# A change to a kernel

A Trainium2 kernel in Tile for eight cores. Each change is traced through the code before it is run; then its result is given, and at the end why.

## The inputs

From the reference program:

~~~python
D_MODEL = 1024
BATCH = 1
SEQ = 256
DEPTH = 1
N_HEADS = 8
HEAD_DIM = 64
ATTN_WIDTH = N_HEADS * HEAD_DIM
CONV_WIDTH = D_MODEL // 2
CONV_KERNEL = 31
MOBA_BLOCK = 256
MOBA_TOPK = 3
Q_CHUNK = 64
D_FF = 4 * D_MODEL
EPS = 1e-6
IN_COLS = 3 * ATTN_WIDTH + 2 * CONV_WIDTH + 2 * D_MODEL
kernel_name = "hybrid_moba_conformer_conv_block"
_drawn_inputs = setup_float32
def setup_float32(seed: int = 0) -> dict:
    key = jax.random.key(0)
    ks = jax.random.split(key, 20)
    n = jax.random.normal
    f = jnp.float32
    return {
        "x": n(ks[0], (BATCH, SEQ, D_MODEL), f),
        "g_mix": 1.0 + 0.02 * n(ks[1], (DEPTH, D_MODEL), f),
        "w_in": n(ks[2], (DEPTH, D_MODEL, IN_COLS), f) * D_MODEL ** -0.5,
        "b_glu": 0.02 * n(ks[3], (DEPTH, 2 * CONV_WIDTH), f),
        "w_dw": n(ks[4], (DEPTH, CONV_KERNEL, CONV_WIDTH), f) * CONV_KERNEL ** -0.5,
        "b_dw": 0.02 * n(ks[5], (DEPTH, CONV_WIDTH), f),
        "ln_g": 1.0 + 0.02 * n(ks[6], (DEPTH, CONV_WIDTH), f),
        "ln_b": 0.02 * n(ks[7], (DEPTH, CONV_WIDTH), f),
        "w_conv_pw": n(ks[8], (DEPTH, CONV_WIDTH, D_MODEL), f) * CONV_WIDTH ** -0.5,
        "b_conv_pw": 0.02 * n(ks[9], (DEPTH, D_MODEL), f),
        "w_attn_up": n(ks[10], (DEPTH, ATTN_WIDTH, D_MODEL), f) * ATTN_WIDTH ** -0.5,
        "w_out": n(ks[11], (DEPTH, D_MODEL, D_MODEL), f) * D_MODEL ** -0.5,
        "g_ffn": 1.0 + 0.02 * n(ks[12], (DEPTH, D_MODEL), f),
        "w_ff1": n(ks[13], (DEPTH, D_MODEL, D_FF), f) * D_MODEL ** -0.5,
        "w_ff2": n(ks[14], (DEPTH, D_FF, D_MODEL), f) * D_FF ** -0.5,
        "g_final": 1.0 + 0.02 * n(ks[15], (D_MODEL,), f),
    }
def setup_float32(seed=0):
    import zlib
    import numpy as np
    out = dict(_drawn_inputs(seed))
    spreads = {}
    factors = {'g_mix': 6.01,
     'b_glu': 8.0,
     'b_dw': 12.966,
     'ln_g': 26.14,
     'ln_b': 26.5,
     'b_conv_pw': 18.977,
     'g_ffn': 8.832,
     'g_final': 8.102}
    for name, (base, spread) in spreads.items():
        noise = np.random.default_rng([zlib.crc32(name.encode()), seed]).standard_normal(out[name].shape)
        drawn = base * np.exp(spread * noise) if base else spread * noise
        out[name] = __import__('jax').numpy.asarray(drawn.astype(out[name].dtype))
    for name, factor in factors.items():
        out[name] = (out[name] * factor).astype(out[name].dtype)
    return out
def setup_inputs():
    return {k: jnp.asarray(v).astype(jnp.bfloat16) for k, v in setup_float32(0).items()}
~~~

## The kernel

This version passes the check below.

~~~python
import concourse.bass as bass
from concourse import mybir
ALL = ("core_a", "core_b", "hbm")
A = mybir.AluOpType
F = mybir.ActivationFunctionType
E = mybir.EngineType
BF = mybir.dt.bfloat16
F32 = mybir.dt.float32
I32 = mybir.dt.int32
X = mybir.AxisListType.X
EPS = 1e-6
def input_shard_spec():
    return {
        "w_dw": (None, None, ALL),
        "b_dw": (None, ALL),
        "w_conv_pw": (None, None, ALL),
        "b_conv_pw": (None, ALL),
        "w_attn_up": (None, None, ALL),
        "w_out": (None, None, ALL),
        "g_ffn": (None, ALL),
        "w_ff1": (None, None, ALL),
        "w_ff2": (None, ALL, None),
    }
def kernel(tc, ins, outs):
    nc = tc.nc
    out = outs[0]
    v, s, g, pe, sp = nc.vector, nc.scalar, nc.gpsimd, nc.tensor, nc.sync
    G = [list(range(8))]
    with tc.sbuf_pool(name="sb", bufs=1) as P, tc.psum_pool(name="ps", bufs=7) as PP, tc.psum_pool(name="pw", bufs=1) as PW:
        def T(shape, dt=BF, name=None):
            return P.tile(shape, dt, name=name)
        def ps(shape, dt=F32):
            return PP.tile(shape, dt, name="bank", tag="bank")
        H = range(2)
        zmsg = [T([128, 38], I32, name=f"zmsg{t}") for t in H]
        zall = [T([128, 8, 38], I32, name=f"zall{t}") for t in H]
        omsg = [T([64, 128], name=f"omsg{t}") for t in H]
        oall = [T([128, 4, 128], name=f"oall{t}") for t in H]
        mmsg = [T([128, 128], name=f"mmsg{t}") for t in H]
        mall = [T([128, 8, 128], name=f"mall{t}") for t in H]
        xmsg = [T([128, 128], name=f"xmsg{t}") for t in H]
        xall = [T([128, 8, 128], name=f"xall{t}") for t in H]
        rmsg = T([128, 2, 128], name="rmsg")
        rall = T([128, 2, 128], name="rall")
        smsg = T([128, 2], I32, name="smsg")
        sall = T([128, 8, 2], I32, name="sall")
        part = [[T([128, 512], name=f"part{t}{n}") for n in H] for t in H]
        yall = [[T([128, 512], name=f"yall{t}{n}") for n in H] for t in H]
        fmsg = [T([64, 256], name=f"fmsg{t}") for t in H]
        fall = [T([64, 8, 256], name=f"fall{t}") for t in H]
        shared = zall + oall + mall + xall + [rall, sall] + yall[0] + yall[1] + fall
        x_sb = T([128, 2, 1024], name="x_sb")
        xin = ins["x"][0].rearrange("(t p) f -> p t f", p=128)
        w_in = ins["w_in"][0]
        wag = T([128, 8, 2, 64], name="wag")
        wqk = T([128, 8, 2, 64], name="wqk")
        wv = T([128, 8, 64], name="wv")
        wga = T([128, 8, 128], name="wga")
        wgc = T([128, 8, 128], name="wgc")
        prow = T([32, 128], name="prow")
        gmix = T([128, 8], name="gmix")
        gB = T([128, 512], name="gB")
        brow = T([128, 832], name="brow")
        wup = T([128, 4, 128], name="wup")
        wcv = T([128, 4, 128], name="wcv")
        wo = T([128, 8, 128], name="wo")
        xmy = T([128, 2, 128], name="xmy")
        w1 = T([128, 8, 512], name="w1")
        w2 = T([128, 4, 1024], name="w2")
        gfin = T([64, 256], name="gfin")
        warm_ps = PW.tile([128, 128], F32, name="warm")
        ones = T([128, 128], name="ones")
        ident = T([128, 128], name="ident")
        mask = T([128, 128], name="mask")
        def warm(n):
            for _ in range(n):
                pe.matmul(warm_ps[:], lhsT=ones[:], rhs=ones[:], start=True, stop=True)
        with tc.manual_schedule(engines={E.PE, E.Activation, E.DVE, E.Pool, E.SP}), \
                tc.collective(replica_groups=G, shared_outs=[a[:] for a in shared], sems=16) as cc:
            sm = list(cc.sems)
            s.dma_start(out=x_sb[:, 0], in_=xin[:, 0])
            s.dma_start(out=x_sb[:, 1], in_=xin[:, 1])
            pid = sp.partition_id()
            def cols(dst, c0, n):
                return sp.dma_start(out=dst, in_=w_in[:, bass.ds(pid * n + c0, n)].rearrange("(p j) d -> p j d", j=8))
            v.memset(ones[:], 1.0)
            v.memset(brow[:], 0.0)
            v.memset(ident[:], 0.0)
            v.memset(prow[:], 0.0)
            g.affine_select(out=ident[:], in_=ident[:], compare_op=A.not_equal, fill=1.0, base=0, pattern=[[-1, 128]], channel_multiplier=1)
            sp.dma_start(out=gmix[:], in_=ins["g_mix"][0].rearrange("(p j) -> p j", j=8))
            cols(wag[:, :, 0], 1536, 64)
            cols(wag[:, :, 1], 2048, 64)
            wdw = ins["w_dw"][0]
            g.dma_start(out=prow[0:15, :], in_=wdw[0:30, :].rearrange("(j two) c -> j (two c)", two=2))
            g.dma_start(out=prow[15:16, 0:64], in_=wdw[30:31, :])
            g.dma_start(out=prow[17:18, :], in_=ins["g_ffn"][0:1, :])
            bgl = ins["b_glu"].rearrange("o (s n) -> o s n", s=2)
            sp.dma_start(out=brow[0:1, 704:832].rearrange("o (s d) -> o s d", s=2), in_=bgl[:, :, bass.ds(pid * 64, 64)])
            sp.dma_start(out=prow[16:17, :].rearrange("o (s d) -> o s d", s=2), in_=bgl[:, :, bass.ds(pid * 64, 64)])
            cols(wqk[:, :, 0], 0, 64)
            cols(wqk[:, :, 1], 512, 64)
            cols(wv[:], 1024, 64)
            cols(wga[:], 2560, 128)
            sp.dma_start(out=brow[0:1, 0:64], in_=ins["b_dw"][0:1, :])
            sp.dma_start(out=brow[0:1, 64:192], in_=ins["b_conv_pw"][0:1, :])
            sp.dma_start(out=brow[0:1, 192:704], in_=ins["ln_b"][0:1, :])
            sp.dma_start(out=gB[:], in_=ins["ln_g"][0].unsqueeze(0).to_broadcast([128, 512]))
            cols(wgc[:], 3584, 128)
            sp.dma_start(out=wup[:], in_=ins["w_attn_up"][0].rearrange("(p c) n -> p c n", c=4))
            sp.dma_start(out=wcv[:], in_=ins["w_conv_pw"][0].rearrange("(p c) n -> p c n", c=4))
            sp.dma_start(out=wo[:], in_=ins["w_out"][0].rearrange("(p j) n -> p j n", j=8))
            sp.dma_start(out=xmy[:], in_=ins["x"][0].rearrange("(t p) f -> p t f", p=128)[:, :, bass.ds(pid * 128, 128)])
            w1v = ins["w_ff1"][0].rearrange("(p j) n -> p j n", j=8)
            w2v = ins["w_ff2"][0].rearrange("(m p) n -> p m n", p=128)
            def after(load, ins):
                tc.add_manual_dep(load.ins, ins.ins.name, mybir.DependencyInfo(mybir.DependencyClass.Sync, mybir.DependencyReason.DATA))
            def ld_w1(ins, *ii):
                for i in ii:
                    after(sp.dma_start(out=w1[:, 2 * i:2 * i + 2], in_=w1v[:, 2 * i:2 * i + 2]), ins)
            def ld_w2(ins, *ii):
                for i in ii:
                    after(sp.dma_start(out=w2[:, i], in_=w2v[:, i]), ins)
            def ld_gfin(ins):
                after(sp.dma_start(out=gfin[:], in_=ins_gf), ins)
            ins_gf = ins["g_final"].rearrange("(q f) -> q f", q=4).unsqueeze(0).to_broadcast([16, 4, 256])
            warm(42)
            zz = T([128, 288], name="zz")
            nhalf = T([128, 1], F32, name="nhalf")
            tiny = T([1, 1], F32, name="tiny")
            v.memset(nhalf[:], -0.5)
            v.memset(mask[:], 0.0)
            g.affine_select(out=mask[:], in_=mask[:], compare_op=A.is_ge, fill=-1e30, base=0, pattern=[[-1, 128]], channel_multiplier=1)
            s.activation(tiny[:], nhalf[0:1, :], F.Tanh)
            v.memset(zz[:], 0.0)
            ident2 = T([128, 128], name="ident2")
            i2 = T([128, 64], name="i2")
            half = T([128, 128], name="half")
            v.memset(half[:], 0.5)
            v.tensor_scalar(ident2[:], ident[:], 2.0, None, op0=A.mult)
            v.tensor_copy(i2[0:64], ident[0:64, 0:64])
            v.tensor_copy(i2[64:128], ident[64:128, 64:128])
            B = T([128, 16], F32, name="B")
            b4 = T([64, 16], F32, name="b4")
            selq = T([128, 4, 64], name="selq")
            rsel = T([128, 2, 64], name="rsel")
            bsum = T([64, 64], F32, name="bsum")
            rpad = T([128, 2, 384], name="rpad")
            def sel_consts():
                v.memset(selq[:], 0.0)
                v.tensor_reduce(B[:], ident[:].rearrange("k (r p) -> k p r", r=8), axis=X, op=A.add)
                for q in range(4):
                    v.tensor_copy(selq[:, q].rearrange("k (p q) -> k q p", q=4)[:, q], B[:])
                for h in H:
                    v.tensor_copy(rsel[:, h].rearrange("k (p q) -> k q p", q=4), ident[:].rearrange("k (q h p) -> k h q p", q=4, h=2)[:, h])
                v.tensor_reduce(b4[:], ident[0:64, 0:64].rearrange("k (p q) -> k p q", q=4), axis=X, op=A.add)
                v.tensor_copy(bsum[:].rearrange("k (p q) -> k p q", q=4), b4[:].unsqueeze(2).to_broadcast([64, 16, 4]))
            xT = T([128, 8, 256], name="xT")
            junk = T([128, 512], name="junk")
            junk2 = T([128, 512], F32, name="junk2")
            ms = T([128, 2, 2], F32, name="ms")
            mse = T([128, 2], F32, name="mse")
            r = T([128, 2], F32, name="r")
            dr = T([128, 2, 128], name="dr")
            gmixf = T([128, 8], F32, name="gmixf")
            hcol = T([128, 32], F32, name="hcol")
            wd = T([128, 16, 64], name="wd")
            def sq(t):
                s.activation(junk[:], x_sb[:, t, 0:512], F.Square, scale=1.0 / 32, accum_out=ms[:, t, 0:1])
                v.tensor_tensor_reduce(out=junk2[:], in0=x_sb[:, t, 512:1024], in1=x_sb[:, t, 512:1024], scale=1.0 / 1024, scalar=0.0, op0=A.mult, op1=A.add, accum_out=ms[:, t, 1:2])
            def rstd(t):
                v.tensor_scalar(mse[:, t:t + 1], ms[:, t, 0:1], ms[:, t, 1:2], EPS, op0=A.add, op1=A.add)
                g.tensor_tensor(r[:, t:t + 1], mse[:, t:t + 1], nhalf[:, 0:1], op=A.pow)
            pb, pa, pc = [None, None], [None, None], [None, None]
            def xt_mm(t):
                pc[t], pb[t], pa[t] = ps([128, 128]), ps([128, 3, 128]), ps([128, 4, 128])
                xv = x_sb[:, t].rearrange("p (f j) -> p j f", j=8)
                pe.matmul(pc[t][:], lhsT=xv[:, 4], rhs=dr[:, t], start=True, stop=True)
                for j in range(3):
                    pe.matmul(pb[t][:, j], lhsT=xv[:, 5 + j], rhs=dr[:, t], start=True, stop=True)
                for j in range(4):
                    pe.matmul(pa[t][:, j], lhsT=xv[:, j], rhs=dr[:, t], start=True, stop=True)
            def mkdr(t):
                v.tensor_scalar(dr[:, t], ident[:], r[:, t:t + 1], None, op0=A.mult)
            def ev4(t):
                ts = slice(t * 128, t * 128 + 128)
                for j in range(1, 4):
                    s.activation(xT[:, 4 + j, ts], pb[t][:, j - 1], F.Copy, scale=gmixf[:, 4 + j:5 + j])
                v.tensor_scalar(xT[:, 4, ts], pc[t][:], gmixf[:, 4:5], None, op0=A.mult)
            def evA(t):
                ts = slice(t * 128, t * 128 + 128)
                v.tensor_tensor(xT[:, 0:4, ts], pa[t][:], gmixf[:, 0:4].unsqueeze(2).to_broadcast([128, 4, 128]), op=A.mult)
            sq(0)
            rstd(0)
            sq(1)
            mkdr(0)
            rstd(1)
            v.tensor_copy(gmixf[:], gmix[:])
            xt_mm(0)
            pt = ps([128, 32], BF)
            pe.transpose(pt[:], prow[:], ident[0:32, 0:32])
            warm(10)
            ev4(0)
            mkdr(1)
            evA(0)
            s.activation(hcol[:], pt[:], F.Copy, scale=0.5)
            for h in H:
                hs = slice(8 * h, 8 * h + 8)
                g.tensor_tensor(wd[:, hs], i2[:].unsqueeze(1).to_broadcast([128, 8, 64]), hcol[:, hs].unsqueeze(2).to_broadcast([128, 8, 64]), op=A.mult)
            xt_mm(1)
            ev4(1)
            evA(1)
            KO = (4, 5, 6, 7, 0, 1, 2, 3)
            def proj(dst, w, t, swap=False, start=True):
                for i, j in enumerate(KO):
                    xs = xT[:, j, t * 128:t * 128 + 128]
                    if swap:
                        pe.matmul(dst, lhsT=xs, rhs=w(j), start=start and (i == 0), stop=(i == 7))
                    else:
                        pe.matmul(dst, lhsT=w(j), rhs=xs, start=start and (i == 0), stop=(i == 7))
            thg = T([64, 256], name="thg")
            qT = T([64, 256], name="qT")
            kT = T([64, 256], name="kT")
            vv = T([128, 2, 64], name="vv")
            pags, pqks, pzs, pvs, psss, ppts, pos = ([None, None] for _ in range(7))
            def pag(t):
                pags[t] = ps([128, 128])
                pe.matmul(pags[t][:], lhsT=brow[:, 704:832], rhs=ones[:], start=True, stop=False)
                proj(pags[t][:], lambda j: wag[:, j].rearrange("p a d -> p (a d)"), t, start=False)
            def glu_act(t):
                s.activation(thg[:, t * 128:t * 128 + 128], pags[t][64:128], F.Tanh, scale=0.5)
            def glu(t):
                ts = slice(t * 128, t * 128 + 128)
                v.scalar_tensor_tensor(zz[0:64, 30 + t * 128:158 + t * 128], thg[:, ts], 1.0, pags[t][0:64], op0=A.add, op1=A.mult)
                v.scalar_tensor_tensor(zz[64:128, 29 + t * 128:157 + t * 128], thg[:, ts], 1.0, pags[t][0:64], op0=A.add, op1=A.mult)
            def qk(t):
                pqks[t] = ps([128, 128])
                proj(pqks[t][:], lambda j: wqk[:, j].rearrange("p a d -> p (a d)"), t)
            def qev(t):
                s.activation(qT[:, t * 128:t * 128 + 128], pqks[t][0:64], F.Copy, scale=0.125)
            def kev(t):
                v.tensor_copy(kT[:, t * 128:t * 128 + 128], pqks[t][64:128])
            def conv(t):
                pzs[t] = pz = ps([128, 64])
                pe.matmul(pz[:], lhsT=ones[:], rhs=brow[:, 0:64], start=True, stop=False)
                for j in range(16):
                    pe.matmul(pz[:], lhsT=zz[:, t * 128 + 2 * j:t * 128 + 2 * j + 128], rhs=wd[:, j], start=False, stop=(j == 15))
            def zout(t):
                v.tensor_copy(zmsg[t][:, 0:32].bitcast(BF), pzs[t][:])
                last = v.bn_stats(zmsg[t][:, 32:38].bitcast(F32), pzs[t][:])
                cc.remote_dma_broadcast_einops(zall[t][:], zmsg[t][:], remote_sem=sm[t], repeat="R p f -> S p R f")
                cc.wait_inc(sm[t], 16, acquire=[zall[t][:]])
                return last
            def vproj(t):
                pvs[t] = ps([128, 64])
                proj(pvs[t][:], lambda j: wv[:, j], t, swap=True)
            def vev(t):
                s.activation(vv[:, t], pvs[t][:], F.Copy)
            nmx = T([128, 2], F32, name="nmx")
            sme = T([128, 2], F32, name="sme")
            rin = T([128, 2], F32, name="rin")
            pex = [T([128, 128 + 128 * t], name=f"pex{t}") for t in H]
            pno = [T([128, 128 + 128 * t], name=f"pno{t}") for t in H]
            pT = [T([128, 128 + 128 * t], name=f"pT{t}") for t in H]
            def score(t):
                n = 128 + 128 * t
                q = qT[:, t * 128:t * 128 + 128]
                psss[t] = pss = ps([128, n])
                if t:
                    pe.matmul(pss[:, 0:128], lhsT=q, rhs=kT[:, 0:128], start=True, stop=True)
                pe.matmul(pss[:, n - 128:n], lhsT=ident[:], rhs=mask[:], start=True, stop=False)
                pe.matmul(pss[:, n - 128:n], lhsT=q, rhs=kT[:, n - 128:n], start=False, stop=True)
            def smax(t):
                v.tensor_reduce(nmx[:, t:t + 1], psss[t][:], axis=X, op=A.max, negate=True)
            def sexp(t):
                s.activation(pex[t][:], psss[t][:], F.Exp, bias=nmx[:, t:t + 1], accum_out=sme[:, t:t + 1])
            def norm(t):
                v.reciprocal(rin[:, t:t + 1], sme[:, t:t + 1])
                v.tensor_scalar(pno[t][:], pex[t][:], rin[:, t:t + 1], None, op0=A.mult)
            def ptr(t):
                ppts[t] = ppt = ps([128, 128 + 128 * t], BF)
                for i in range(1 + t):
                    pe.transpose(ppt[:, 128 * i:128 * i + 128], pno[t][:, 128 * i:128 * i + 128], ident[:])
            def ptev(t):
                s.activation(pT[t][:], ppts[t][:], F.Copy)
            def pvm(t):
                pos[t] = po = ps([64, 128])
                for i in range(1 + t):
                    pe.matmul(po[:], lhsT=vv[:, i], rhs=pT[t][:, 128 * i:128 * i + 128], start=(i == 0), stop=(i == t))
            def oout(t):
                last = s.activation(omsg[t][:], pos[t][:], F.Copy)
                cc.remote_dma_broadcast_einops(oall[t][:], omsg[t][:], remote_sem=sm[2 + t], repeat="R (p c) f -> S (R p) c f", sizes={"p": 16})
                cc.wait_inc(sm[2 + t], 16, acquire=[oall[t][:]])
                return last
            thgate = [T([128, 2, 128], name=f"thgate{t}") for t in H]
            pgs = [None, None]
            def gates(t, i):
                if i == 0:
                    pgs[t] = ps([128, 2, 128])
                w = wgc if i else wga
                proj(pgs[t][:, i], lambda j: w[:, j], t)
            def gtanh(t):
                s.activation(thgate[t][:], pgs[t][:], F.Tanh, scale=0.5)
            zst = [T([128, 8, 6], F32, name=f"zst{t}") for t in H]
            mv = [T([128, 2], F32, name=f"mv{t}") for t in H]
            ve = T([128, 2], F32, name="ve")
            lr = T([128, 2], F32, name="lr")
            dl = [T([128, 128], name=f"dl{t}") for t in H]
            zg = [T([128, 512], name=f"zg{t}") for t in H]
            th = [T([128, 4, 128], name=f"th{t}") for t in H]
            cz = [T([128, 4, 128], name=f"cz{t}") for t in H]
            def ln_a(t):
                v.tensor_copy(zst[t][:], zall[t][:, :, 32:38].bitcast(F32))
                v.bn_aggr(mv[t][:], zst[t][:].rearrange("p r s -> p (r s)"))
                v.tensor_scalar(ve[:, t:t + 1], mv[t][:, 1:2], EPS, None, op0=A.add)
                g.tensor_tensor(lr[:, t:t + 1], ve[:, t:t + 1], nhalf[:], op=A.pow)
            def ln_b(t):
                v.scalar_tensor_tensor(zg[t][:].rearrange("p (r c) -> p r c", r=8), zall[t][:, :, 0:32].bitcast(BF), mv[t][:, 0:1],
                                       gB[:].rearrange("p (r c) -> p r c", r=8), op0=A.subtract, op1=A.mult)
            def ln_d(t):
                v.tensor_scalar(dl[t][:], ident[:], lr[:, t:t + 1], 0.5, op0=A.mult, op1=A.mult)
            pzts = [None, None]
            def ln_c(t):
                pzts[t] = pzt = [ps([128, 2, 128]) for _ in H]
                zv = zg[t][:].rearrange("p (f c) -> p c f", c=4)
                lb = brow[:, 192:704].rearrange("o (f c) -> o c f", c=4)
                for c in range(4):
                    d = pzt[c // 2][:, c % 2]
                    pe.matmul(d, lhsT=lb[:, c], rhs=half[:], start=True, stop=False)
                    pe.matmul(d, lhsT=zv[:, c], rhs=dl[t][:], start=False, stop=True)
            def silu(t):
                for h in H:
                    s.activation(th[t][:, 2 * h:2 * h + 2], pzts[t][h][:], F.Tanh)
                    v.scalar_tensor_tensor(cz[t][:, 2 * h:2 * h + 2], th[t][:, 2 * h:2 * h + 2], 1.0, pzts[t][h][:], op0=A.add, op1=A.mult)
            m0 = [T([128, 128], F32, name=f"m0{t}") for t in H]
            m1 = [T([128, 128], F32, name=f"m1{t}") for t in H]
            def branch_a(t):
                p = ps([128, 128])
                for c in range(4):
                    pe.matmul(p[:], lhsT=wup[:, c], rhs=oall[t][:, c], start=(c == 0), stop=(c == 3))
                v.scalar_tensor_tensor(m0[t][:], thgate[t][:, 0], 1.0, p[:], op0=A.add, op1=A.mult)
            def branch_c(t):
                p = ps([128, 128])
                pe.matmul(p[:], lhsT=brow[:, 64:192], rhs=ones[:], start=True, stop=False)
                for c in range(4):
                    pe.matmul(p[:], lhsT=wcv[:, c], rhs=cz[t][:, c], start=False, stop=(c == 3))
                v.scalar_tensor_tensor(m1[t][:], thgate[t][:, 1], 1.0, p[:], op0=A.add, op1=A.mult)
            def merge(t):
                last = v.tensor_tensor(mmsg[t][:], m0[t][:], m1[t][:], op=A.add)
                cc.remote_dma_broadcast_einops(mall[t][:], mmsg[t][:], remote_sem=sm[4 + t], repeat="R (p j) f -> S (R p) j f", sizes={"p": 16})
                cc.wait_inc(sm[4 + t], 16, acquire=[mall[t][:]])
                return last
            junk3 = T([128, 128], name="junk3")
            def x2(t):
                p = ps([128, 128])
                pe.matmul(p[:], lhsT=xmy[:, t], rhs=ident2[:], start=True, stop=False)
                for j in range(8):
                    pe.matmul(p[:], lhsT=wo[:, j], rhs=mall[t][:, j], start=False, stop=(j == 7))
                last = v.tensor_scalar(xmsg[t][:], p[:], hcol[:, 17:18], None, op0=A.mult)
                cc.remote_dma_broadcast_einops(xall[t][:], xmsg[t][:], remote_sem=sm[6 + t], repeat="R (p j) f -> S (R p) j f", sizes={"p": 16})
                cc.wait_inc(sm[6 + t], 16, acquire=[xall[t][:]])
                return last
            def x2rows(t):
                p = ps([128, 128])
                pe.matmul(p[:], lhsT=ident2[:], rhs=xmy[:, t], start=True, stop=False)
                for j in range(8):
                    pe.matmul(p[:], lhsT=mall[t][:, j], rhs=wo[:, j], start=False, stop=(j == 7))
                s.activation(rmsg[:, t], p[:], F.Copy, scale=0.5)
                s.activation(junk3[:], p[:], F.Square, scale=0.5, accum_out=smsg[:, t:t + 1].bitcast(F32))
            def rowex():
                cc.remote_dma_broadcast_einops(sall[:], smsg[:], remote_sem=sm[8], repeat="R p f -> S p R f")
                cc.wait_inc(sm[8], 16, acquire=[sall[:]])
                cc.remote_dma_broadcast_einops(rall[:].rearrange("p t c -> p (t c)"), rmsg[:].rearrange("p t c -> p (t c)"), remote_sem=sm[9], rearrange="R (S p) c -> S (R p) c", sizes={"p": 16})
                cc.wait_inc(sm[9], 16, acquire=[rall[:]])
            rl = [T([128, 4, 128], name=f"rl{t}") for t in H]
            aT = [T([128, 4, 128], name=f"aT{t}") for t in H]
            r2e = T([128, 2], F32, name="r2e")
            r2 = T([128, 2], F32, name="r2")
            def ff1(t):
                for h in H:
                    p = ps([128, 2, 128])
                    for m in H:
                        mm = 2 * h + m
                        for j in range(8):
                            pe.matmul(p[:, m], lhsT=w1[:, j, 128 * mm:128 * mm + 128], rhs=xall[t][:, j], start=(j == 0), stop=(j == 7))
                    hs = slice(2 * h, 2 * h + 2)
                    s.activation(rl[t][:, hs], p[:], F.Relu)
                    v.tensor_tensor(aT[t][:, hs], rl[t][:, hs], rl[t][:, hs], op=A.mult)
            def rstats():
                v.tensor_reduce(r2e[:], sall[:].bitcast(F32).rearrange("p r t -> p t r"), axis=X, op=A.add)
                v.tensor_scalar(r2e[:], r2e[:], 1.0 / 1024, EPS, op0=A.mult, op1=A.add)
                v.reciprocal(r2[:], r2e[:])
            def ff2(t, n):
                pp = [ps([128, 256]) for _ in H]
                for m in range(4):
                    for h in H:
                        pe.matmul(pp[h][:], lhsT=aT[t][:, m], rhs=w2[:, m, 512 * n + 256 * h:512 * n + 256 * h + 256], start=(m == 0), stop=(m == 3))
                s.activation(part[t][n][:, 0:256], pp[0][:], F.Copy, scale=r2[:, t:t + 1])
                v.tensor_scalar(part[t][n][:, 256:512], pp[1][:], r2[:, t:t + 1], None, op0=A.mult)
                sem = sm[10 + 2 * t + n]
                cc.remote_dma_broadcast_einops(yall[t][n][:], part[t][n][:], remote_sem=sem, rearrange="R (S p) c -> S (R p) c", sizes={"p": 16})
                cc.wait_inc(sem, 16, acquire=[yall[t][n][:]])
            fs = T([64, 2], F32, name="fs")
            fe = T([64, 2], F32, name="fe")
            fr = T([64, 2], F32, name="fr")
            pfi = [None, None]
            def resid(t):
                pfi[t] = ps([64, 256])
                for h in H:
                    pe.matmul(pfi[t][:], lhsT=rsel[:, h], rhs=rpad[:, t, 128 - 128 * h:384 - 128 * h] if h else rpad[:, t, 128:384], start=(h == 0), stop=False)
            def ysum(t, n):
                for q in H:
                    pe.matmul(pfi[t][:], lhsT=selq[:, 2 * n + q], rhs=yall[t][n][:, 256 * q:256 * q + 256], start=False, stop=(n == 1 and q == 1))
            def final(t):
                tt = slice(t, t + 1)
                s.activation(junk[0:64, 0:256], pfi[t][:], F.Square, scale=1.0 / 32, accum_out=fs[:, tt])
                pfs = ps([64, 1])
                pe.matmul(pfs[:], lhsT=bsum[:], rhs=fs[:, tt], start=True, stop=True)
                v.tensor_scalar(fe[:, tt], pfs[:], EPS, None, op0=A.add)
                g.tensor_tensor(fr[:, tt], fe[:, tt], nhalf[0:64], op=A.pow)
                v.scalar_tensor_tensor(fmsg[t][:], pfi[t][:], fr[:, tt], gfin[:], op0=A.mult, op1=A.mult)
                cc.remote_dma_broadcast_einops(fall[t][:], fmsg[t][:], remote_sem=sm[14 + t], repeat="R p f -> S p R f")
                cc.wait_inc(sm[14 + t], 16, acquire=[fall[t][:]])
            pag(0)
            glu_act(0)
            glu(0)
            qk(0)
            qev(0)
            pag(1)
            glu_act(1)
            glu(1)
            qk(1)
            qev(1)
            kev(0)
            conv(0)
            kev(1)
            zout(0)
            conv(1)
            z1 = zout(1)
            score(0)
            smax(0)
            sexp(0)
            vproj(0)
            vev(0)
            score(1)
            smax(1)
            sexp(1)
            vproj(1)
            vev(1)
            gates(0, 0)
            norm(0)
            ptr(0)
            ptev(0)
            norm(1)
            ptr(1)
            gates(0, 1)
            pvm(0)
            oout(0)
            ptev(1)
            ln_a(0)
            ln_b(0)
            gates(1, 0)
            pvm(1)
            o1 = oout(1)
            ln_a(1)
            gtanh(0)
            ln_d(0)
            ln_c(0)
            silu(0)
            ln_b(1)
            gates(1, 1)
            gtanh(1)
            branch_a(0)
            branch_c(0)
            ln_d(1)
            ln_c(1)
            e0 = merge(0)
            silu(1)
            branch_a(1)
            branch_c(1)
            e1 = merge(1)
            sel_consts()
            v.memset(rpad[:], 0.0)
            x2(0)
            x2rows(0)
            xx = x2(1)
            x2rows(1)
            rowex()
            ld_w1(z1, 0, 1)
            ld_w1(o1, 2, 3)
            ld_w2(e0, 0)
            ld_w2(e1, 1)
            ld_w2(xx, 2, 3)
            ld_gfin(xx)
            ff1(0)
            ff1(1)
            rstats()
            g.tensor_copy(rpad[:, :, 128:256], rall[:])
            ff2(0, 0)
            ff2(0, 1)
            ff2(1, 0)
            resid(0)
            resid(1)
            ff2(1, 1)
            ysum(0, 0)
            ysum(0, 1)
            ysum(1, 0)
            final(0)
            ysum(1, 1)
            final(1)
            for t in H:
                eng = sp if t else s
                eng.dma_start(out=out[0, 128 * t:128 * t + 128, :].rearrange("(R p) (q f) -> p q R f", R=8, q=4), in_=fall[t][:])
~~~

## The check

Each version is built for the chip and then run in the instruction-level simulator with its race detector on. The run must end, and the outputs must be finite and agree with the reference within bounds. A version can fail by a data race, a semaphore race, a deadlock, NaN or inf, wrong values, a read of memory that it has not written, or a refusal by the build. The simulator fills memory that was never written with NaN and refuses most reads of bytes that still belong to an earlier tile. Tile gives a tile its slot at its first write; tiles of one tag take their slots in the order in which the code first writes them, while other ready work may be reordered; a deadlock over slots is found when the kernel is built.

## Change 1, to the kernel above

~~~diff
--- before.py
+++ after.py
@@ -106,15 +106,14 @@
             sp.dma_start(out=brow[0:1, 64:192], in_=ins["b_conv_pw"][0:1, :])
             sp.dma_start(out=brow[0:1, 192:704], in_=ins["ln_b"][0:1, :])
             sp.dma_start(out=gB[:], in_=ins["ln_g"][0].unsqueeze(0).to_broadcast([128, 512]))
-            cols(wgc[:], 3584, 128)
-            sp.dma_start(out=wup[:], in_=ins["w_attn_up"][0].rearrange("(p c) n -> p c n", c=4))
-            sp.dma_start(out=wcv[:], in_=ins["w_conv_pw"][0].rearrange("(p c) n -> p c n", c=4))
-            sp.dma_start(out=wo[:], in_=ins["w_out"][0].rearrange("(p j) n -> p j n", j=8))
-            sp.dma_start(out=xmy[:], in_=ins["x"][0].rearrange("(t p) f -> p t f", p=128)[:, :, bass.ds(pid * 128, 128)])
             w1v = ins["w_ff1"][0].rearrange("(p j) n -> p j n", j=8)
             w2v = ins["w_ff2"][0].rearrange("(m p) n -> p m n", p=128)
             def after(load, ins):
                 tc.add_manual_dep(load.ins, ins.ins.name, mybir.DependencyInfo(mybir.DependencyClass.Sync, mybir.DependencyReason.DATA))
+            def ld(ins, dst, src):
+                after(sp.dma_start(out=dst, in_=src), ins)
+            def ld_wgc(ins):
+                after(cols(wgc[:], 3584, 128), ins)
             def ld_w1(ins, *ii):
                 for i in ii:
                     after(sp.dma_start(out=w1[:, 2 * i:2 * i + 2], in_=w1v[:, 2 * i:2 * i + 2]), ins)
@@ -146,11 +145,12 @@
             rsel = T([128, 2, 64], name="rsel")
             bsum = T([64, 64], F32, name="bsum")
             rpad = T([128, 2, 384], name="rpad")
+            v.memset(selq[:], 0.0)
+            v.tensor_reduce(B[:], ident[:].rearrange("k (r p) -> k p r", r=8), axis=X, op=A.add)
+            for q in range(4):
+                v.tensor_copy(selq[:, q].rearrange("k (p q) -> k q p", q=4)[:, q], B[:])
             def sel_consts():
-                v.memset(selq[:], 0.0)
-                v.tensor_reduce(B[:], ident[:].rearrange("k (r p) -> k p r", r=8), axis=X, op=A.add)
-                for q in range(4):
-                    v.tensor_copy(selq[:, q].rearrange("k (p q) -> k q p", q=4)[:, q], B[:])
+                v.memset(rpad[:], 0.0)
                 for h in H:
                     v.tensor_copy(rsel[:, h].rearrange("k (p q) -> k q p", q=4), ident[:].rearrange("k (q h p) -> k h q p", q=4, h=2)[:, h])
                 v.tensor_reduce(b4[:], ident[0:64, 0:64].rearrange("k (p q) -> k p q", q=4), axis=X, op=A.add)
@@ -185,6 +185,8 @@
             def ev4(t):
                 ts = slice(t * 128, t * 128 + 128)
                 for j in range(1, 4):
+                    if t == 0 and j == 2:
+                        s.activation(hcol[:], pt[:], F.Copy, scale=0.5)
                     s.activation(xT[:, 4 + j, ts], pb[t][:, j - 1], F.Copy, scale=gmixf[:, 4 + j:5 + j])
                 v.tensor_scalar(xT[:, 4, ts], pc[t][:], gmixf[:, 4:5], None, op0=A.mult)
             def evA(t):
@@ -203,10 +205,11 @@
             ev4(0)
             mkdr(1)
             evA(0)
-            s.activation(hcol[:], pt[:], F.Copy, scale=0.5)
-            for h in H:
-                hs = slice(8 * h, 8 * h + 8)
-                g.tensor_tensor(wd[:, hs], i2[:].unsqueeze(1).to_broadcast([128, 8, 64]), hcol[:, hs].unsqueeze(2).to_broadcast([128, 8, 64]), op=A.mult)
+            for h in range(4):
+                hs = slice(4 * h, 4 * h + 4)
+                g.tensor_tensor(wd[:, hs], i2[:].unsqueeze(1).to_broadcast([128, 4, 64]), hcol[:, hs].unsqueeze(2).to_broadcast([128, 4, 64]), op=A.mult)
+            gid = g.partition_id()
+            g.tensor_copy(xmy[:], x_sb[:, :, bass.ds(gid * 128, 128)])
             xt_mm(1)
             ev4(1)
             evA(1)
@@ -243,8 +246,9 @@
             def conv(t):
                 pzs[t] = pz = ps([128, 64])
                 pe.matmul(pz[:], lhsT=ones[:], rhs=brow[:, 0:64], start=True, stop=False)
-                for j in range(16):
-                    pe.matmul(pz[:], lhsT=zz[:, t * 128 + 2 * j:t * 128 + 2 * j + 128], rhs=wd[:, j], start=False, stop=(j == 15))
+                for j in range(15):
+                    pe.matmul(pz[:], lhsT=zz[:, t * 128 + 2 * j:t * 128 + 2 * j + 128], rhs=wd[:, j], start=False, stop=False)
+                pe.matmul(pz[:], lhsT=zz[0:64, t * 128 + 30:t * 128 + 158], rhs=wd[0:64, 15], start=False, stop=True)
             def zout(t):
                 v.tensor_copy(zmsg[t][:, 0:32].bitcast(BF), pzs[t][:])
                 last = v.bn_stats(zmsg[t][:, 32:38].bitcast(F32), pzs[t][:])
@@ -313,6 +317,7 @@
                 v.tensor_copy(zst[t][:], zall[t][:, :, 32:38].bitcast(F32))
                 v.bn_aggr(mv[t][:], zst[t][:].rearrange("p r s -> p (r s)"))
                 v.tensor_scalar(ve[:, t:t + 1], mv[t][:, 1:2], EPS, None, op0=A.add)
+            def ln_p(t):
                 g.tensor_tensor(lr[:, t:t + 1], ve[:, t:t + 1], nhalf[:], op=A.pow)
             def ln_b(t):
                 v.scalar_tensor_tensor(zg[t][:].rearrange("p (r c) -> p r c", r=8), zall[t][:, :, 0:32].bitcast(BF), mv[t][:, 0:1],
@@ -377,14 +382,14 @@
             r2e = T([128, 2], F32, name="r2e")
             r2 = T([128, 2], F32, name="r2")
             def ff1(t):
-                for h in H:
-                    p = ps([128, 2, 128])
-                    for m in H:
-                        mm = 2 * h + m
-                        for j in range(8):
-                            pe.matmul(p[:, m], lhsT=w1[:, j, 128 * mm:128 * mm + 128], rhs=xall[t][:, j], start=(j == 0), stop=(j == 7))
-                    hs = slice(2 * h, 2 * h + 2)
-                    s.activation(rl[t][:, hs], p[:], F.Relu)
+                n = 4 if t == 0 else 2
+                pp = [ps([128, 4 // n, 128]) for _ in range(n)]
+                order = [(j, m) for j in range(8) for m in range(4)] if t == 0 else [(j, m) for m in range(4) for j in range(8)]
+                for j, m in order:
+                    pe.matmul(pp[m * n // 4][:, m % (4 // n)], lhsT=w1[:, j, 128 * m:128 * m + 128], rhs=xall[t][:, j], start=(j == 0), stop=(j == 7))
+                for h in range(n):
+                    hs = slice(4 // n * h, 4 // n * h + 4 // n)
+                    s.activation(rl[t][:, hs], pp[h][:], F.Relu)
                     v.tensor_tensor(aT[t][:, hs], rl[t][:, hs], rl[t][:, hs], op=A.mult)
             def rstats():
                 v.tensor_reduce(r2e[:], sall[:].bitcast(F32).rearrange("p r t -> p t r"), axis=X, op=A.add)
@@ -426,72 +431,77 @@
             glu(0)
             qk(0)
             qev(0)
+            kev(0)
             pag(1)
             glu_act(1)
-            glu(1)
-            qk(1)
-            qev(1)
-            kev(0)
             conv(0)
-            kev(1)
-            zout(0)
-            conv(1)
-            z1 = zout(1)
+            z0 = zout(0)
+            ld(z0, wup[:], ins["w_attn_up"][0].rearrange("(p c) n -> p c n", c=4))
+            ld_wgc(z0)
             score(0)
             smax(0)
             sexp(0)
             vproj(0)
             vev(0)
+            glu(1)
+            qk(1)
+            qev(1)
+            norm(0)
+            kev(1)
+            conv(1)
+            z1 = zout(1)
+            ld(z1, wcv[:], ins["w_conv_pw"][0].rearrange("(p c) n -> p c n", c=4))
+            ld(z1, wo[:], ins["w_out"][0].rearrange("(p j) n -> p j n", j=8))
+            ptr(0)
+            ptev(0)
             score(1)
             smax(1)
+            pvm(0)
             sexp(1)
+            ln_a(0)
+            ln_p(0)
+            o0 = oout(0)
+            ld_w1(o0, 0)
             vproj(1)
             vev(1)
             gates(0, 0)
-            norm(0)
-            ptr(0)
-            ptev(0)
+            ln_b(0)
             norm(1)
             ptr(1)
-            gates(0, 1)
-            pvm(0)
-            oout(0)
             ptev(1)
-            ln_a(0)
-            ln_b(0)
-            gates(1, 0)
-            pvm(1)
-            o1 = oout(1)
-            ln_a(1)
-            gtanh(0)
             ln_d(0)
             ln_c(0)
             silu(0)
-            ln_b(1)
-            gates(1, 1)
-            gtanh(1)
+            pvm(1)
+            ln_a(1)
+            ln_p(1)
+            o1 = oout(1)
+            ld_w1(o1, 1, 2, 3)
+            gates(0, 1)
+            gtanh(0)
             branch_a(0)
             branch_c(0)
+            e0 = merge(0)
+            ld_w2(e0, 0)
+            ln_b(1)
             ln_d(1)
             ln_c(1)
-            e0 = merge(0)
+            gates(1, 0)
+            gates(1, 1)
             silu(1)
+            gtanh(1)
             branch_a(1)
             branch_c(1)
+            x2(0)
             e1 = merge(1)
+            ld_w2(e1, 1)
+            x2rows(0)
             sel_consts()
-            v.memset(rpad[:], 0.0)
-            x2(0)
-            x2rows(0)
             xx = x2(1)
+            ld_w2(xx, 2, 3)
+            ld_gfin(xx)
             x2rows(1)
             rowex()
-            ld_w1(z1, 0, 1)
-            ld_w1(o1, 2, 3)
-            ld_w2(e0, 0)
-            ld_w2(e1, 1)
-            ld_w2(xx, 2, 3)
-            ld_gfin(xx)
             ff1(0)
             ff1(1)
             rstats()
@@ -499,9 +509,9 @@
             ff2(0, 0)
             ff2(0, 1)
             ff2(1, 0)
+            ff2(1, 1)
             resid(0)
             resid(1)
-            ff2(1, 1)
             ysum(0, 0)
             ysum(0, 1)
             ysum(1, 0)
~~~

### Trace

1. The hunks, in order.
 - The SP loads of `wgc`, `wup`, `wcv`, `wo` and `xmy` leave the prologue. `ld` and `ld_wgc` are added, each tying a load to an instruction.
 - The `selq` and `B` constants move up. The `rpad` memset moves into `sel_consts`.
 - `hcol` is written inside `ev4` at t=0, j=2.
 - `wd` is built in four chunks. `xmy` becomes a Pool copy of `x_sb` at `gid * 128`.
 - The last tap of `conv` uses 64 partitions.
 - `ln_p` is split off `ln_a`.
 - `ff1` uses 4 tiles for t=0 and 2 for t=1, all tag "bank".
 - The body is reordered, and `ff2(1, 1)` precedes `resid`.

2. Late weight loads: does each come before its reader, with its dependency pointing backwards? `wup` and `wgc` follow `z0 = zout(0)`; the first readers are `branch_a(0)` and `gates(0, 1)`, both later. `wcv` and `wo` follow `z1`; `branch_c(0)` and `x2(0)` are later. `ld_w1(o0, 0)` writes j 0..1 and `ld_w1(o1, 1, 2, 3)` writes j 2..7, so all 8 are covered before `ff1(0)`. `ld_w2` covers 0, 1, 2, 3 and `gfin` follows `xx`. Every `after` names an instruction already issued, since `zout`, `oout`, `merge` and `x2` return `last`. The parameter `ins` hides the dictionary inside `ld`, but the source AP is formed by the caller. SP in program order meets no wait on a later instruction.

3. `xmy`: are the bytes the same? The removed load took rows `(t p)` as `p t f`, columns `pid*128` to +128. `x_sb[:, t]` is `xin[:, t]`, the same arrangement, complete over 1024 columns, so the slice is [128, 2, 128] and core 7 ends at 896+128=1024. It is an SBUF-to-SBUF copy on Pool with no PSUM operand. It is issued after both `x_sb` loads, and Tile records the read-after-write. First readers are `x2` and `x2rows`, much later. A register offset on the SBUF source keeps dim 0 as partitions, as the Trainium skill's SBUF page requires. `g.partition_id()` mirrors `sp.partition_id()`.

4. `hcol`: does `pt` exist when `ev4(0)` runs? `pt = ps([128, 32], BF)` and the transpose precede `ev4(0)`, so the closure resolves and PE has written it. It is written once, since t == 1 skips it. `wd` chunks 0:4, 4:8, 8:12, 12:16 cover all 16 taps. `hcol[:, 17:18]` in `x2` is covered.

5. `conv`: is the dropped half zero? `prow[15:16, 0:64]` holds tap 30, and `prow[15, 64:128]` keeps the memset zero, so `wd[64:128, 15]` was 0. Dropping it leaves the value. `lhsT` is [64, 128] and `rhs` [64, 64], both from partition 0; `score` already mixes K=128 and K=64 in one group.

6. `conv(0)` now runs before `glu(1)`: does it read unwritten columns? Full taps j=0, 7, 14 read columns 0..127, 14..141, 28..155. `glu(0)` writes the upper half at 29..156 and the lower half at 30..157; columns below are zero. The last tap reads lower 30..157. All are present. `glu(1)` writes lower 158..285 and upper 157..284, disjoint from these reads. `conv(1)` follows `glu(1)`; its last tap reads 158..285, complete.

7. Bank slots, seven. First writes: 1-3 `pc0 pb0 pa0`, 4 `pt`, 5-7 the t=1 set, 8 `pag0`, 9 `qk0`, 10 `pag1`, 11 `conv0`, 12 `score0`, 13 `vproj0`, 14 `qk1`, 15 `conv1`, 16 `ptr0`, 17 `score1`, 18 `pvm0`, 19 `vproj1`, 20 `pgs0`, 21 `ptr1`, 22-23 `ln_c(0)`, 24 `pvm1`, 25-26 branches, 27-28 `ln_c(1)`, 29 `pgs1`, 30-31 branches, 32-35 `x2` and `x2rows`. The long-lived ones are `pag1` and `pgs0`. Tile 17 needs a slot: the last read of tile 10, `glu(1)`, is earlier. Tile 27 needs a slot: the last read of tile 20, `gtanh(0)`, is earlier. Tile 14 needs 7: `evA(1)` is earlier. Tile 31 needs a slot too: tile 24 is read by `oout(1)`, earlier.

8. `ff1`: tiles 36-39 need 29-32, whose last reads `gtanh(1)`, the branches and `x2(0)` are issued. For t=0, `m * 4 // 4` = m and index 0, so each of four interleaved groups owns a bank; no `first_mm` clears another, the hazard of the Trainium skill's PSUM page. For t=1, m outer gives tiles 0,0,1,1, halves 0,1,0,1, each group closed before the next opens. `hs` is one block wide for t=0, two for t=1; `rl` and `aT` are fully covered.

9. Tail: `ff2` takes 42-49, `pfi` 50-51, `pfs` 52-53. Tile 50 needs 43, evacuated in `ff2(0, 0)`; 53 needs 46. `pfi[1]` stays open through `final(0)`, in its own bank. `rpad` is zeroed in `sel_consts`, before `g.tensor_copy` fills it, and `resid` is later still.

10. Attention and gate order. `score(0)` has `qev(0)` and `kev(0)`; `score(1)` has `kev(1)`. `ptr(0)` follows `norm(0)`, `pvm(0)` follows `ptev(0)` and `vev(0)`, `pvm(1)` follows `ptev(1)` and `vev(1)`. `ln_p` precedes `ln_d` for both t; `ln_b` follows `ln_a`. `gates(0, 1)` restarts the bank of `gates(0, 0)`, but that group is finished and only bits are cleared. `branch_c(1)` follows `silu(1)` and `gtanh(1)`.

11. Semaphores: could the moved `x2(0)` before `merge(1)` hang the cores? Each semaphore keeps its one broadcast and its one wait for 16. All cores run the same order, and every wait is preceded by its own send, so no core waits on a send that sits behind a later wait. Each shared buffer is received into once, so no early peer overwrites a live read.

12. `selq` and `B`: they are created above the moved lines, and `ident` is written earlier; `ysum` is later. No new SBUF tile is made, so space is unchanged.

13. Weighing: no step left a fault. The riskiest new access is the register-offset Pool read of `x_sb`, closed by the matching layout and the 1024 bound. The next is the early `conv(0)`, closed by the 64-partition last tap. A pass is forecast, with the remaining doubt on builder handling of that dynamic slice.

Verdict before the run: it passes the check (chance of passing: 85 in 100).

### Result

The version passed the check.

## Why change 1 passed

A near version read memory that it had not written, or went out of bounds:

~~~text
concourse.bass_interp.WorkerFailure: Worker process crashed during simulation: 1 (exit code 1), 3 (exit code 1), 4 (exit code 1), 5 (exit code 1), 6 (exit code 1), 7 (exit code 1)
Worker 1 raised RuntimeError: Attempt to read data for sbuf tensor wgc_140 (id: 43) accessed memory that's uninitialized
(The other workers' errors are in this exception's `raised`, and on stderr.)
~~~

From that version to this one (the hunks that bear on the fault; 4 others are left out):

~~~diff
--- before.py
+++ after.py
@@ -436,4 +437,6 @@
             conv(0)
             z0 = zout(0)
+            ld(z0, wup[:], ins["w_attn_up"][0].rearrange("(p c) n -> p c n", c=4))
+            ld_wgc(z0)
             score(0)
             smax(0)
@@ -448,4 +451,6 @@
             conv(1)
             z1 = zout(1)
+            ld(z1, wcv[:], ins["w_conv_pw"][0].rearrange("(p c) n -> p c n", c=4))
+            ld(z1, wo[:], ins["w_out"][0].rearrange("(p j) n -> p j n", j=8))
             ptr(0)
             ptev(0)
@@ -487,19 +495,12 @@
             x2(0)
             e1 = merge(1)
+            ld_w2(e1, 1)
             x2rows(0)
             sel_consts()
             xx = x2(1)
+            ld_w2(xx, 2, 3)
+            ld_gfin(xx)
             x2rows(1)
             rowex()
-            ld(z0, wup[:], ins["w_attn_up"][0].rearrange("(p c) n -> p c n", c=4))
-            ld_wgc(z0)
-            ld(z1, wcv[:], ins["w_conv_pw"][0].rearrange("(p c) n -> p c n", c=4))
-            ld(z1, wo[:], ins["w_out"][0].rearrange("(p j) n -> p j n", j=8))
-            ld_w1(o0, 0)
-            ld_w1(o1, 1, 2, 3)
-            ld_w2(e0, 0)
-            ld_w2(e1, 1)
-            ld_w2(xx, 2, 3)
-            ld_gfin(xx)
             ff1(0)
             ff1(1)
~~~

The place that could most easily have broken is the trace order of the weight loads that left the prologue. The dependency on `z0` in `ld_wgc(z0)` only says when the load may start. What makes a reader wait is that the load's write is traced before the read, so the read is recorded as read-after-write on `wgc`.

Here `ld_wgc(z0)` stands two lines after `z0 = zout(0)`, and the first reader, `gates(0, 1)`, comes later. `wup` likewise precedes `branch_a(0)`, and `wcv` and `wo` after `z1` precede `branch_c(0)` and `x2(0)`.

In the near version the whole block stood after `rowex()`. `gates(0, 1)` was then traced with no earlier write of `wgc`, so it waited for nothing. The message names that tensor: `wgc_140` "accessed memory that's uninitialized". `wup`, `wcv` and `wo` had the same defect there, though the message names only `wgc`. `w1`, `w2` and `gfin` still preceded `ff1(0)`.

In the kernel before change 1, `cols(wgc[:], 3584, 128)` in the prologue protected the read. The rule follows from the code order and the message.

On a chip. No chip run of this version is shown, and a pass in the simulator leaves that open.

The trace in hindsight. The forecast was right. Step 2 decided it: it named `gates(0, 1)` and `branch_a(0)` as first readers of `wgc` and `wup`, and `branch_c(0)` and `x2(0)` for `wcv` and `wo`, all after their loads. The slot count recounts to 53 "bank" tiles, and the tap columns 28..155, 30..157 and 158..285 hold. The result settles the doubt in step 13 about the register-offset slice of `x_sb`, for the build and the simulator only. Step 3 left that slice partly to builder behaviour that the printed lines do not show.

To carry over. When loads leave a prologue and are tied to a later instruction, check for each destination that the load is still traced before its first reader. A manual dependency on the load orders its start and does nothing for a reader traced earlier.
